# A change to a kernel

A Trainium2 kernel in Tile for eight cores. Each change is traced through the code before it is run; then its result is given, and at the end why.

## The inputs

From the reference program:

~~~python
D_MODEL = 1024
BATCH = 1
SEQ = 512
DEPTH = 1
HEAD_DIM = 64
N_MOBA_HEADS = 6
N_SB_HEADS = 6
N_MEM_HEADS = 4
MOBA_WIDTH = N_MOBA_HEADS * HEAD_DIM
SB_WIDTH = N_SB_HEADS * HEAD_DIM
MEM_WIDTH = N_MEM_HEADS * HEAD_DIM
N_MEM = 256
MOBA_BLOCK = 256
MOBA_TOPK = 3
MOBA_QCHUNK = 64
SB_QBLOCK = 128
N_BUCKETS = 32
MAX_DISTANCE = 128
N_GROUPS = 4
EXPERTS_PER_GROUP = 8
N_EXPERTS = N_GROUPS * EXPERTS_PER_GROUP
EXPERT_TOPK = 2
D_EXPERT = 512
MOE_BLOCK = 256
N_BRANCH = 3
PROJ_WIDTH = 3 * MOBA_WIDTH + 3 * SB_WIDTH + MEM_WIDTH + N_BRANCH * D_MODEL
DEEPNORM_ALPHA = (2.0 * DEPTH) ** 0.25
DEEPNORM_BETA = (8.0 * DEPTH) ** -0.25
LN_EPS = 1e-5
NEG = -1e30
kernel_name = "hybrid_moba_stickbreak_memxattn_hiermoe_deepnorm"
_drawn_inputs = setup_float32
def setup_float32(seed: int = 0) -> dict:
    key = jax.random.key(0)
    ks = jax.random.split(key, 20)
    f32 = jnp.float32
    L, D = DEPTH, D_MODEL
    def nrm(k, shape, scale):
        return jax.random.normal(k, shape, f32) * scale
    return {
        "x": nrm(ks[0], (BATCH, SEQ, D), 1.0),
        "mem": nrm(ks[1], (BATCH, N_MEM, D), 1.0),
        "w_in": nrm(ks[2], (L, D, PROJ_WIDTH), D ** -0.5),
        "w_mem_kv": nrm(ks[3], (L, D, 2 * MEM_WIDTH), D ** -0.5),
        "rel_bias": nrm(ks[4], (N_BUCKETS, N_MOBA_HEADS), 0.5),
        "w_br_moba": nrm(ks[5], (L, MOBA_WIDTH, D), MOBA_WIDTH ** -0.5),
        "w_br_sb": nrm(ks[6], (L, SB_WIDTH, D), SB_WIDTH ** -0.5),
        "w_br_mem": nrm(ks[7], (L, MEM_WIDTH, D), MEM_WIDTH ** -0.5),
        "w_out": nrm(ks[8], (L, D, D), D ** -0.5 * DEEPNORM_BETA),
        "ln1_g": 1.0 + nrm(ks[9], (L, D), 0.02),
        "ln1_b": nrm(ks[10], (L, D), 0.02),
        "w_router_group": nrm(ks[11], (L, D, N_GROUPS), D ** -0.5),
        "b_router_group": nrm(ks[12], (L, N_GROUPS), 0.01),
        "w_router_expert": nrm(ks[13], (L, D, N_EXPERTS), D ** -0.5),
        "b_router_expert": nrm(ks[14], (L, N_EXPERTS), 0.01),
        "w_gate": nrm(ks[15], (L, N_EXPERTS, D, D_EXPERT), D ** -0.5),
        "w_up": nrm(ks[16], (L, N_EXPERTS, D, D_EXPERT), D ** -0.5),
        "w_down": nrm(ks[17], (L, N_EXPERTS, D_EXPERT, D), D_EXPERT ** -0.5 * DEEPNORM_BETA),
        "ln2_g": 1.0 + nrm(ks[18], (L, D), 0.02),
        "ln2_b": nrm(ks[19], (L, D), 0.02),
    }
def setup_float32(seed=0):
    import zlib
    import numpy as np
    out = dict(_drawn_inputs(seed))
    spreads = {}
    factors = {'b_router_group': 7.592, 'b_router_expert': 7.561, 'ln2_g': 2.913, 'ln2_b': 2.842}
    for name, (base, spread) in spreads.items():
        noise = np.random.default_rng([zlib.crc32(name.encode()), seed]).standard_normal(out[name].shape)
        drawn = base * np.exp(spread * noise) if base else spread * noise
        out[name] = __import__('jax').numpy.asarray(drawn.astype(out[name].dtype))
    for name, factor in factors.items():
        out[name] = (out[name] * factor).astype(out[name].dtype)
    return out
def setup_inputs():
    return {k: jnp.asarray(v).astype(jnp.bfloat16) for k, v in setup_float32(0).items()}
~~~

## The kernel

This version passes the check below. Parts that the changes do not touch are left out, as marked.

~~~python
import math
from contextlib import ExitStack
import numpy as np
import ml_dtypes
from concourse import mybir
import concourse.bass as bass
ds = bass.ds
BF = mybir.dt.bfloat16
F32 = mybir.dt.float32
U32 = mybir.dt.uint32
ALU = mybir.AluOpType
ACT = mybir.ActivationFunctionType
AX = mybir.AxisListType
ALPHA = 2.0 ** 0.25
EPS = 1e-5
NEG = -1e30
C = 64
GROUPS = [list(range(8))]
_DBG = None
def input_shard_spec():
    ax = ("core_a", "core_b", "hbm")
    return {
        "w_gate": (None, ax, None, None),
        "w_up": (None, ax, None, None),
        "w_down": (None, ax, None, None),
    }
def _bucket(rel):
    rel = np.maximum(rel, 0)
    relf = np.maximum(rel, 1).astype(np.float32)
    large = 16 + (np.log(relf / np.float32(16)) / np.float32(math.log(8.0)) * np.float32(16)).astype(np.int32)
    return np.where(rel < 16, rel, np.minimum(large, 31))
def _consts():
    i = np.arange(128)
    ident = np.eye(128)
# ... lines 35 to 43 left out
    iot = np.broadcast_to(np.arange(64), (128, 64))
    selh = np.zeros((128, 128))
    selh[0, 0:64] = 1.0
    selh[1, 64:128] = 1.0
    cb = np.concatenate([us, band, iot, selh], axis=1)
    m = np.arange(384)
    rel = m - 127
    oh = np.zeros((33, 384))
    oh[_bucket(rel), m] = (rel >= 0).astype(np.float32)
    oh[31, :] -= 1.0
    oh[32, :] = rel < 0
    pair = (1.0 / 1024) * (i[:, None] % 64 == i[None, :] % 64)
    colg = np.broadcast_to(np.arange(32) // 8, (128, 32))
    io32 = np.broadcast_to(np.arange(32), (128, 32))
    of = np.ones((128, 64))
    eps = np.full((128, 1), EPS / ALPHA ** 2)
    cf = np.concatenate([pair, colg, io32, of, eps], axis=1)
    b = ml_dtypes.bfloat16
    return ca.astype(b), cb.astype(b), oh.astype(b), cf.astype(np.float32)
def dump(nc, name, ap):
    if _DBG is None:
        return
    t = nc.dram_tensor("dbg_" + name, list(ap.shape), ap.dtype, kind="ExternalOutput")
    nc.sync.dma_start(out=t[tuple(slice(None) for _ in ap.shape)], in_=ap)
    _DBG.append("dbg_" + name)
def kernel(tc, ins, outs):
    nc = tc.nc
# ... lines 71 to 75 left out
    bias_d = nc.dram_tensor("bias_row", [384], BF)
    with tc.sbuf_pool(name="wt", bufs=1) as wp, tc.psum_pool(name="ps", bufs=7) as pp, \
            tc.psum_pool(name="wps", bufs=1) as wpp:
        es = ExitStack()
        sp = es.enter_context(tc.sbuf_pool(name="early", bufs=1))
        def ps(name):
            return pp.tile([128, 512], F32, name=name, tag="ps")
        def psb(name):
            return pp.tile([128, 1024], BF, name=name, tag="ps")
        def table(name, after):
            t = nc.scalar.preload_act_table_set(name)
            tc.add_manual_dep(t.ins, after.ins.name,
                              mybir.DependencyInfo(mybir.DependencyClass.NoSync, mybir.DependencyReason.DATA), reason="table order")
        pid = nc.sync.partition_id()
# ... lines 90 to 92 left out
        dum = wp.tile([128, 512], BF, name="dum")
        nc.vector.memset(dum[:], 0.0)
        wps = wpp.tile([128, 512], F32, name="wps")
        def keep_busy(n, w=512):
            for _ in range(n):
                tc.keep_in_program_order(nc.tensor.matmul(wps[:, 0:w], dum[:, 0:128], dum[:, 0:w], start=True, stop=True))
        keep_busy(6)
        ca = wp.tile([128, 6, 128], BF, name="ca")
        cav = ca_d[:, :].rearrange("p (a b) -> p a b", a=6)
        nc.sync.dma_start(out=ca[:, 0, :], in_=cav[:, 0, :])
        IDN, ANT, ONE, NT, NO, NEGM = (ca[:, i, :] for i in range(6))
        win = ins["w_in"][0]
        wmk = ins["w_mem_kv"][0]
        x = sp.tile([128, 4, 1024], BF, name="x", tag="x")
        xv = ins["x"][0].rearrange("(j p) d -> p j d", p=128)
        for j in range(4):
            nc.sync.dma_start(out=x[:, j, :], in_=xv[:, j, :])
        W = sp.tile([128, 8, 3, 2, 64], BF, name="W")
        WM = sp.tile([128, 8, 4, 64], BF, name="WM")
        rb = wp.tile([33, 1], BF, name="rb")
        nc.vector.memset(rb[32:33, :], NEG)
        oh = wp.tile([33, 384], BF, name="oh")
        cb = wp.tile([128, 560], BF, name="cb")
        US = cb[:, 0:128]
        BAND = cb[:, 128:368]
        IOT = cb[:, 368:432]
        SELH = cb[0:2, 432:560]
        cf = wp.tile([128, 257], F32, name="cf")
        PAIR = cf[:, 0:128]
        COLG = cf[0:64, 128:160]
        IO32 = cf[0:64, 160:192]
        ONEF = cf[:, 192:256]
        EPSC = cf[:, 256:257]
        lnr = wp.tile([2, 4, 512], BF, name="lnr")
        WRe = wp.tile([128, 8, 32], BF, name="WRe")
        WRg = wp.tile([128, 8, 4], BF, name="WRg")
        gb = wp.tile([128, 2, 8], BF, name="gb")
        BRb = wp.tile([1, 40], BF, name="BRb")
        nc.gpsimd.memset(BRb[:], NEG)
        xo = sp.tile([64, 1024], BF, name="xo")
        xov = ins["x"][0].rearrange("(j s p) d -> j (s p) d", j=4, p=16)
        small = [(cb[:], cb_d[:, :]), (cf[:], cf_d[:, :])]
        for i, nm in enumerate(("ln1_g", "ln1_b", "ln2_g", "ln2_b")):
            small.append((lnr[:, i, :], ins[nm][0].rearrange("(h d) -> h d", h=2)))
        small += [(BRb[:, 0:4], ins["b_router_group"][0:1, :]), (BRb[:, 8:40], ins["b_router_expert"][0:1, :])]
        small += [(WRg[:], ins["w_router_group"][0].rearrange("(p k) c -> p k c", k=8)),
                  (WRe[:], ins["w_router_expert"][0].rearrange("(p k) c -> p k c", k=8))]
        small += [(gb[:, 0, :], ins["ln1_g"][0].rearrange("(p k) -> p k", k=8)),
                  (gb[:, 1, :], ins["ln1_b"][0].rearrange("(p k) -> p k", k=8))]
        for j in range(4):
            small.append((xo[j * 16:(j + 1) * 16, :], xov[j, ds(pid * 16, 16), :]))
        def few(n):
            for _ in range(min(n, len(small))):
                o, i = small.pop(0)
                nc.sync.dma_start(out=o, in_=i)
        def head_w(t, b):
            o = b * 1152 + t * 384
            nc.sync.dma_start(out=W[:, :, t, b, :],
                              in_=win[:, ds(hab * 64 + o, 64)].rearrange("(k p) c -> p k c", p=128))
        nc.sync.dma_start(out=oh[:], in_=oh_d[:, :])
        nc.sync.dma_start(out=rb[0:32, :], in_=ins["rel_bias"][:, ds(hab, 1)])
        head_w(0, 0)
        head_w(0, 1)
# ... lines 156 to 160 left out
        mem = sp.tile([128, 2, 1024], BF, name="mem")
# ... lines 162 to 169 left out
        WG = sp.tile([128, 8, 384], BF, name="WG")
# ... lines 171 to 173 left out
        WBR = sp.tile([128, 8, 1024], BF, name="WBR")
        wchain = []
        def wdma(out, in_):
            d = nc.sync.dma_start(out=out, in_=in_)
            if len(wchain) >= 4:
                tc.add_manual_dep(d.ins, wchain[-4].ins.name,
                                  mybir.DependencyInfo(mybir.DependencyClass.Sync, mybir.DependencyReason.DATA),
                                  reason="weight prefetch depth")
            wchain.append(d)
# ... lines 183 to 187 left out
        WO = sp.tile([128, 8, 1024], BF, name="WO")
# ... lines 189 to 191 left out
        EW = []
        def load_expert(pool, e):
            g = pool.tile([128, 8, 512], BF, name=f"wg{e}")
            u = pool.tile([128, 8, 512], BF, name=f"wu{e}")
            d = pool.tile([128, 4, 1024], BF, name=f"wd{e}")
# ... lines 197 to 209 left out
        xT = sp.tile([128, 8, 512], BF, name="xT")
# ... lines 211 to 219 left out
        brow = sp.tile([1, 384], BF, name="brow")
        nc.vector.tensor_copy(brow[:], br_ps[0:1, 0:384])
        H = sp.tile([128, 256], BF, name="H")
        bv = brow[:, 0:256]
        nc.scalar.dma_start(out=H[:], in_=bass.AP(bv.tensor, bv.offset, [list(bv.ap[0]), [1, 128], [1, 256]]))
        qT = sp.tile([128, 512], BF, name="qT")
        kTa = sp.tile([128, 512], BF, name="kTa")
        kTb = sp.tile([128, 512], BF, name="kTb")
        V = sp.tile([128, 4, 2, 64], BF, name="V")
        Vm = sp.tile([128, 2, 64], BF, name="Vm")
        qm = sp.tile([128, 512], BF, name="qm")
        km = sp.tile([128, 256], BF, name="km")
# ... lines 232 to 242 left out
        pv = ps("v")
        def vproj(j):
            for k in range(8):
                nc.tensor.matmul(pv[:, j * 128:(j + 1) * 128], xT[:, k, j * 128:(j + 1) * 128],
                                 W[:, k, 2].rearrange("p a c -> p (a c)"), start=(k == 0), stop=(k == 7))
        vproj(0)
        zps = {}
        SPm = sp.tile([128, 4, 512], BF, name="SPm")
        AP = sp.tile([128, 2, 4, 512], BF, name="AP", tag="x")
        AT, Pa = AP[:, 0], AP[:, 1]
        for kc in (3, 2, 1, 0):
            w = 512 - 128 * kc
            z = ps(f"z{kc}")
            nc.tensor.matmul(z[:, 0:w], kTb[:, kc * 128:(kc + 1) * 128], qT[:, kc * 128:512], start=True, stop=False)
            nc.tensor.matmul(z[:, 0:128], IDN, NEGM, start=False, stop=True)
            sp_last = nc.scalar.activation(SPm[:, kc, 0:w], z[:, 0:w], ACT.Softplus)
            zps[kc] = z
        table("exp_and_others", sp_last)
        for j in range(1, 4):
            vproj(j)
        nc.vector.tensor_copy(V[:], pv[:].rearrange("p (j a c) -> p j a c", j=4, a=2))
        def gate(b):
            p = ps("g")
            for k in range(8):
                nc.tensor.matmul(p[:], WG[:, k, b * 128:(b + 1) * 128], xT[:, k, :], start=(k == 0), stop=(k == 7))
            th = sp.tile([128, 512], F32, name="th", bufs=2)
            last = nc.scalar.activation(th[:], p[:], ACT.Tanh, scale=0.5)
            nc.gpsimd.tensor_scalar(GT[:, :, b, :].rearrange("p s (j t) -> p j s t", j=4),
                                    th[:].rearrange("p (j s t) -> p j s t", j=4, s=8), 0.5 / ALPHA, 0.5 / ALPHA,
                                    op0=ALU.mult, op1=ALU.add)
            return last
        GT = sp.tile([128, 8, 3, 64], BF, name="GT")
        mx = sp.tile([128, 4], F32, name="mx")
        nmx = sp.tile([128, 4], F32, name="nmx")
        rs = sp.tile([128, 4], F32, name="rs")
        def moba_scores(qc):
            w = 128 * (qc + 1)
            s = ps("s")
            nc.tensor.matmul(s[:, 0:w], qT[:, qc * 128:(qc + 1) * 128], kTa[:, 0:w], start=True, stop=False)
            k0 = max(0, qc - 1)
            for kc in range(k0, qc + 1):
                nc.tensor.matmul(s[:, kc * 128:(kc + 1) * 128], H[:, (qc - kc) * 128:(qc - kc + 1) * 128], ANT,
                                 start=False, stop=(kc == qc))
            nc.vector.reduce_max(mx[:, qc:qc + 1], s[:, 0:w], axis=AX.X)
            nc.vector.tensor_scalar(nmx[:, qc:qc + 1], mx[:, qc:qc + 1], -1.0, None, op0=ALU.mult)
            nc.scalar.activation(Pa[:, qc, 0:w], s[:, 0:w], ACT.Exp, bias=nmx[:, qc:qc + 1], accum_out=rs[:, qc:qc + 1])
        def sb_sum(kc):
            w = 512 - 128 * kc
            z = zps[kc]
            for k2 in range(3, kc, -1):
                nc.tensor.matmul(z[:, (k2 - kc) * 128:w], NO, SPm[:, k2, 0:512 - 128 * k2], start=False, stop=False, skip_group_check=True)
            nc.tensor.matmul(z[:, 0:w], NT, SPm[:, kc, 0:w], start=False, stop=True, skip_group_check=True)
            nc.scalar.activation(AT[:, kc, 0:w], z[:, 0:w], ACT.Exp)
# ... lines 296 to 303 left out
        mT = sp.tile([128, 8, 256], BF, name="mT")
# ... lines 305 to 327 left out
        Yn = sp.tile([128, 4, 192], BF, name="Yn")
# ... lines 329 to 334 left out
        mm = sp.tile([128, 4], F32, name="mm")
        nmm = sp.tile([128, 4], F32, name="nmm")
        ms = sp.tile([128, 4], F32, name="ms")
        Pm = sp.tile([128, 4, 256], BF, name="Pm")
        for h2 in range(2):
# ... lines 340 to 349 left out
        PTa = sp.tile([128, 4, 512], BF, name="PTa")
# ... lines 351 to 369 left out
        ra = sp.tile([128, 4], F32, name="ra")
# ... lines 371 to 373 left out
        PTm = sp.tile([128, 4, 2, 128], BF, name="PTm")
# ... lines 375 to 385 left out
        rm = sp.tile([128, 4], F32, name="rm")
# ... lines 387 to 390 left out
        Gr = sp.tile([128, 8, 3, 64], BF, name="Gr")
        Yr = sp.tile([64, 3, 8, 64], BF, name="Yr")
        with tc.collective(replica_groups=GROUPS, shared_outs=[Gr[:], Yr[:]], sems=4) as cc:
# ... lines 394 to 396 left out
            for b in range(3):
                if b == 2:
                    last_tanh = gate(b)
                cc.remote_dma_broadcast_einops(Gr[:, :, b, :], GT[:, :, b, :],
                                               remote_sem=cc.sems[1 + b], rearrange="R p S c -> S p R c")
            cc.wait_inc(cc.sems[0], 48, acquire=[Yr[:]])
            for b in range(3):
                cc.wait_inc(cc.sems[1 + b], 16, acquire=[Gr[:, :, b, :]])
        table("natural_log_exp_and_others", last_tanh)
        dump(nc, "Yr", Yr[:])
        dump(nc, "Gr", Gr[:])
        t = psb("ytp")
        for i in range(3):
            nc.tensor.transpose(t[:, i * 64:(i + 1) * 64], Yr[:, 0, 2 * i:2 * i + 2, :].rearrange("p a c -> p (a c)"), IDN[0:64, 0:64])
            nc.tensor.transpose(t[:, (3 + i) * 64:(4 + i) * 64], Yr[:, 1, 2 * i:2 * i + 2, :].rearrange("p a c -> p (a c)"), IDN[0:64, 0:64])
        for i in range(2):
            nc.tensor.transpose(t[:, (6 + i) * 64:(7 + i) * 64], Yr[:, 2, 2 * i:2 * i + 2, :].rearrange("p a c -> p (a c)"), IDN[0:64, 0:64])
        yT = sp.tile([128, 8, 64], BF, name="yT")
        nc.vector.tensor_copy(yT[:], t[:, 0:512].rearrange("p (i t) -> p i t", i=8))
        mg = sp.tile([128, 8, 64], BF, name="mg")
        Gv = Gr[:].rearrange("p r b t -> p (r b) t")
        tm = []
        for b, (i0, i1) in enumerate(((0, 3), (3, 6), (6, 8))):
            p = ps("brp")
            for c in range(8):
                for i in range(i0, i1):
                    nc.tensor.matmul(p[:, c * 64:(c + 1) * 64], WBR[:, i, c * 128:(c + 1) * 128], yT[:, i, :],
                                     start=(i == i0), stop=(i == i1 - 1))
            tb = sp.tile([128, 8, 64], BF, name=f"tb{b}")
            pv = p[:].rearrange("p (c t) -> p c t", c=8)
            if b < 2:
                nc.vector.tensor_tensor(tb[:], pv, Gv[:, b * 8:b * 8 + 8], op=ALU.mult)
                tm.append(tb)
                if b == 1:
                    nc.vector.tensor_tensor(tm[0][:], tm[0][:], tm[1][:], op=ALU.add)
            else:
                for q in range(2):
                    c4 = slice(q * 4, q * 4 + 4)
                    nc.vector.tensor_tensor(tb[:, c4], pv[:, c4], Gv[:, b * 8 + q * 4:b * 8 + q * 4 + 4], op=ALU.mult)
                    nc.vector.tensor_tensor(mg[:, c4], tm[0][:, c4], tb[:, c4], op=ALU.add)
        LN = wp.tile([128, 4, 512], BF, name="LN")
        for i in range(4):
            p = ps("lnp")
            nc.tensor.matmul(p[:], SELH, lnr[:, i, :], start=True, stop=True)
            nc.scalar.copy(LN[:, i, :], p[:])
        WRb = sp.tile([128, 8, 40], BF, name="WRb")
        nc.gpsimd.memset(WRb[:], 0.0)
        nc.gpsimd.tensor_copy(WRb[:, :, 0:4], WRg[:])
        nc.gpsimd.tensor_copy(WRb[:, :, 8:40], WRe[:])
        WRx = wp.tile([128, 8, 40], F32, name="WRx")
        gcb = sp.tile([128, 2, 8, 64], BF, name="gcb")
        nc.gpsimd.tensor_tensor(WRx[:], WRb[:], gb[:, 0, :].unsqueeze(2).to_broadcast([128, 8, 40]), op=ALU.mult)
        for i in range(2):
            nc.gpsimd.tensor_copy(gcb[:, i], gb[:, i, :].unsqueeze(2).to_broadcast([128, 8, 64]))
        p = ps("s12")
        for k in range(8):
            nc.tensor.matmul(p[0:64, 0:40], gcb[:, 0, k, :], WRb[:, k, :], start=(k == 0), stop=(k == 7))
        nc.tensor.matmul(p[0:64, 40:80], ONE[0:1, 0:64], BRb[:], start=True, stop=False)
        for k in range(8):
            nc.tensor.matmul(p[0:64, 40:80], gcb[:, 1, k, :], WRb[:, k, :], start=False, stop=(k == 7))
        S12 = wp.tile([64, 80], F32, name="S12")
        nc.scalar.copy(S12[:], p[0:64, 0:80])
        def ln_begin(src_ps):
            m2 = wp.tile([128, 2], F32, name="m2", bufs=2)
            nc.vector.reduce_sum(m2[:, 0:1], src_ps, axis=AX.X)
            sq = wp.tile([128, 512], BF, name="sq")
            nc.scalar.activation(sq[:], src_ps, ACT.Square, accum_out=m2[:, 1:2])
            return m2
        def ln_sums(src_ps, m2):
            tc.keep_in_program_order(nc.tensor.matmul(sps[:, 0:2], PAIR, m2[:], start=True, stop=True))
        def ln_finish():
            mo = wp.tile([128, 4], F32, name="mo", bufs=2)
            nc.vector.tensor_copy(mo[:, 0:1], sps[:, 0:1])
            nc.vector.scalar_tensor_tensor(mo[:, 2:3], mo[:, 0:1], mo[:, 0:1], sps[:, 1:2], op0=ALU.mult, op1=ALU.subtract)
            nc.scalar.activation(mo[:, 2:3], mo[:, 2:3], ACT.Ln, scale=-1.0, bias=EPSC)
            nc.scalar.activation(mo[:, 3:4], mo[:, 2:3], ACT.Exp, scale=-0.5)
            return mo
        mix = ps("mix")
        for h in range(2):
            nc.tensor.matmul(mix[h * 64:(h + 1) * 64, :], IDN[0:64, 0:64], xo[:, h * 512:(h + 1) * 512], start=True, stop=False,
                             skip_group_check=True)
        for c in range(8):
            for h in range(2):
                nc.tensor.matmul(mix[h * 64:(h + 1) * 64, :], mg[:, c, :], WO[:, c, h * 512:(h + 1) * 512],
                                 start=False, stop=(c == 7), skip_group_check=True)
        msum = ln_begin(mix[:])
        rp = ps("rp")
        sps = ps("sps")
        for k in range(8):
            o = rp[:, k * 64:(k + 1) * 64]
            nc.tensor.matmul(o, xo[:, k:1024:8], IDN[0:64, 0:64], start=True, stop=False)
            for i in range(8):
                nc.tensor.matmul(o, WO[:, i, k:1024:8], mg[:, i, :], start=False, stop=(i == 7))
            if k == 4:
                ln_sums(mix[:], msum)
        es.close()
        es = ExitStack()
        sp = es.enter_context(tc.sbuf_pool(name="late", bufs=1, reuse_waits="tile"))
        load_expert(sp, 3)
        def ln_apply(src_ps, mo, gi, out):
            xr = sp.tile([128, 512], F32, name="xr", bufs=2)
            nc.vector.scalar_tensor_tensor(xr[:], src_ps, mo[:, 0:1], LN[:, gi, :], op0=ALU.subtract, op1=ALU.mult)
            nc.vector.scalar_tensor_tensor(out, xr[:], mo[:, 3:4], LN[:, gi + 1, :], op0=ALU.mult, op1=ALU.add)
            return xr
        rT = sp.tile([128, 8, 64], F32, name="rT")
        nc.scalar.copy(rT[:], rp[:].rearrange("p (k t) -> p k t", k=8))
        lg = ps("lg")
        for k in range(8):
            nc.tensor.matmul(lg[0:64, 0:40], rT[:, k, :], WRx[:, k, :], start=(k == 0), stop=(k == 7))
        x1b = sp.tile([128, 512], BF, name="x1b")
        x1l = sp.tile([128, 512], BF, name="x1l")
        mo = ln_finish()
        xr = ln_apply(mix[:], mo, 0, x1b[:])
        x1 = sp.tile([128, 512], F32, name="x1")
        L = sp.tile([64, 40], F32, name="L")
        nc.vector.scalar_tensor_tensor(L[:], S12[:, 0:40], mo[0:64, 0:1], lg[0:64, 0:40], op0=ALU.mult, op1=ALU.subtract)
        nc.vector.tensor_scalar(ed0 := sp.tile([64, 1], F32, name="nr")[:], mo[0:64, 3:4], -1.0, None, op0=ALU.mult)
        nc.vector.scalar_tensor_tensor(L[:], L[:], ed0, S12[:, 40:80], op0=ALU.mult, op1=ALU.add)
        dump(nc, "L", L[:])
        g8 = sp.tile([64, 8], F32, name="g8")
        gi8 = sp.tile([64, 8], U32, name="gi8")
        nc.vector.max(g8[:], L[:, 0:8])
        nc.vector.max_index(gi8[:], g8[:], L[:, 0:8])
        gf = sp.tile([64, 1], F32, name="gf")
        nc.vector.tensor_copy(gf[:], gi8[:, 0:1])
        gd = sp.tile([64, 4], F32, name="gd")
        nc.vector.tensor_scalar(gd[:], L[:, 0:4], g8[:, 0:1], None, op0=ALU.subtract)
        ge = sp.tile([64, 4], F32, name="ge")
        gs = sp.tile([64, 1], F32, name="gs")
        nc.scalar.activation(ge[:], gd[:], ACT.Exp, accum_out=gs[:])
        Lm = sp.tile([64, 32], F32, name="Lm")
        nc.vector.tensor_scalar(Lm[:], COLG, gf[:], NEG, op0=ALU.not_equal, op1=ALU.mult)
        nc.vector.tensor_tensor(Lm[:], Lm[:], L[:, 8:40], op=ALU.add)
        e8 = sp.tile([64, 8], F32, name="e8")
        ei8 = sp.tile([64, 8], U32, name="ei8")
        nc.vector.max(e8[:], Lm[:])
        nc.vector.max_index(ei8[:], e8[:], Lm[:])
        ef = sp.tile([64, 2], F32, name="ef")
        nc.vector.tensor_copy(ef[:], ei8[:, 0:2])
        ed = sp.tile([64, 4], F32, name="ed")
# ... lines 537 to 539 left out
        wts = sp.tile([64, 2], F32, name="wts")
        nc.vector.reciprocal(wts[:, 0:1], ed[:, 2:3])
        nc.vector.tensor_tensor(wts[:, 1:2], wts[:, 0:1], ed[:, 1:2], op=ALU.mult)
        Gd = sp.tile([64, 32], F32, name="Gd")
        G2 = sp.tile([64, 32], F32, name="G2")
# ... lines 545 to 547 left out
        G4 = sp.tile([128, 4, 4], F32, name="G4")
        X1r = sp.tile([128, 4, 2, 512], BF, name="X1r")
        with tc.collective(replica_groups=GROUPS, shared_outs=[G4[:], X1r[:]], sems=2) as cc:
# ... lines 551 to 554 left out
            cc.remote_dma_broadcast_einops(G4[:], Gd[:], remote_sem=sem2, rearrange="R (j p) (S e) -> S (R p) j e",
                                           sizes={"j": 4, "e": 4})
            cc.wait_inc(sem2, 16, acquire=[G4[:]])
            cc.wait_inc(sem, 32, acquire=[X1r[:]])
        dump(nc, "Gd", Gd[:])
        dump(nc, "G4", G4[:])
        dump(nc, "X1r", X1r[:])
        table("silu_and_others", last_exp)
        Mk = sp.tile([128, 4, 4], BF, name="Mk")
        nc.vector.tensor_scalar(Mk[:], G4[:], 0.0, None, op0=ALU.is_gt)
        CX = sp.tile([128, 4, 4], BF, name="CX")
# ... lines 566 to 572 left out
        ps4 = sp.tile([128, 4, 4], F32, name="ps4")
        nc.vector.tensor_scalar(ps4[:], Mk[:], -1e6, 1e6, op0=ALU.mult, op1=ALU.add)
        nc.vector.tensor_tensor(ps4[:], ps4[:], pos[:, 0:16].rearrange("p (j e) -> p j e", j=4), op=ALU.add)
        G4b = sp.tile([128, 4, 4], BF, name="G4b")
        nc.vector.tensor_copy(G4b[:], G4[:])
        P = sp.tile([128, 4, 4, C], BF, name="P")
# ... lines 579 to 583 left out
        tc.add_manual_dep(x1i.ins, lastP.ins.name, mybir.DependencyInfo(mybir.DependencyClass.NoSync, mybir.DependencyReason.DATA),
                          reason="after dispatch")
        XG = sp.tile([128, 2, 8, 128], BF, name="XG")
        PT = sp.tile([128, 2, 4, 128], BF, name="PT")
        gsl = sp.tile([128, 2], F32, name="gsl")
        Ys = sp.tile([128, 2, 1024], BF, name="Ys")
        for pr in range(2):
            for q2 in range(2):
                p = ps("xg")
                for c4 in range(4):
                    for j in range(4):
                        nc.tensor.matmul(p[:, c4 * 128:(c4 + 1) * 128], X1r[:, j, q2, c4 * 128:(c4 + 1) * 128],
                                         P[:, j, 2 * pr:2 * pr + 2, :].rearrange("p e c -> p (e c)"), start=(j == 0), stop=(j == 3))
                pv = p[:].rearrange("p (c s) -> p c s", c=4)
                if q2 == 0:
                    nc.vector.tensor_copy(XG[:, pr, 0:4, :], pv)
                else:
                    nc.scalar.copy(XG[:, pr, 4:8, :], pv)
            gp = ps("gp")
            for j in range(4):
                nc.tensor.matmul(gp[:, 0:2], P[:, j, 2 * pr:2 * pr + 2, :].rearrange("p e c -> p (e c)"),
                                 G4b[:, j, 2 * pr:2 * pr + 2], start=(j == 0), stop=(j == 3))
            nc.vector.tensor_scalar(gsl[0:64, pr:pr + 1], gp[0:64, 0:1], 1.0 / ALPHA, None, op0=ALU.mult)
            nc.vector.tensor_scalar(gsl[64:128, pr:pr + 1], gp[64:128, 1:2], 1.0 / ALPHA, None, op0=ALU.mult)
            t = psb("ptp")
            for j in range(4):
                nc.tensor.transpose(t[:, j * 128:(j + 1) * 128], P[:, j, 2 * pr:2 * pr + 2, :].rearrange("p e c -> p (e c)"), IDN)
            nc.vector.tensor_copy(PT[:, pr], t[:, 0:512].rearrange("p (j t) -> p j t", j=4))
        for pr in range(2):
            py = [ps("py0"), ps("py1")]
            hs = []
            for e2 in range(2):
                e = pr * 2 + e2
                pg, pu = ps("pg"), ps("pu")
                for (t, w) in ((pg, 0), (pu, 1)):
                    for f in range(4):
                        for k in range(8):
                            nc.tensor.matmul(t[:, f * 64:(f + 1) * 64], EW[e][w][:, k, f * 128:(f + 1) * 128],
                                             XG[:, pr, k, e2 * 64:(e2 + 1) * 64], start=(k == 0), stop=(k == 7))
                sg = sp.tile([128, 256], F32, name="sg", bufs=2)
                nc.scalar.activation(sg[:], pg[:, 0:256], ACT.Silu)
                hh = sp.tile([128, 4, 64], BF, name="hh", bufs=4)
                nc.vector.tensor_tensor(hh[:].rearrange("p f c -> p (f c)"), sg[:], pu[:, 0:256], op=ALU.mult)
                hs.append(hh)
            for h in range(2):
                for f in range(4):
                    for e2 in range(2):
                        nc.tensor.matmul(py[h][e2 * 64:(e2 + 1) * 64, :], hs[e2][:, f, :], EW[pr * 2 + e2][2][:, f, h * 512:(h + 1) * 512],
                                         start=(f == 0), stop=(f == 3))
                if h == 0:
                    nc.vector.tensor_scalar(Ys[:, pr, 0:512], py[0][:], gsl[:, pr:pr + 1], None, op0=ALU.mult)
                else:
                    nc.scalar.activation(Ys[:, pr, 512:1024], py[1][:], ACT.Copy, scale=gsl[:, pr:pr + 1])
        Part = sp.tile([128, 4, 1024], BF, name="Part")
        for j in range(4):
            for h in range(2):
                p = ps("po")
                for pr in range(2):
                    nc.tensor.matmul(p[:], PT[:, pr, j, :], Ys[:, pr, h * 512:(h + 1) * 512], start=(pr == 0), stop=(pr == 1))
                if h == 0:
                    nc.vector.tensor_copy(Part[:, j, 0:512], p[:])
                else:
                    last_cp = nc.scalar.copy(Part[:, j, 512:1024], p[:])
        dump(nc, "Part", Part[:])
        table("natural_log_exp_and_others", last_cp)
        Rr = sp.tile([128, 4, 1024], BF, name="Rr")
        with tc.collective(replica_groups=GROUPS, shared_outs=[Rr[:]], sems=4) as cc:
            for j in range(4):
                cc.remote_dma_broadcast_einops(Rr[:, j, :], Part[:, j, :], remote_sem=cc.sems[j], rearrange="R (S p) d -> S (R p) d")
            for j in range(4):
                cc.wait_inc(cc.sems[j], 16, acquire=[Rr[:, j, :]])
        zf = ps("zf")
        nc.tensor.matmul(zf[:], IDN, x1b[:], start=True, stop=False)
        nc.tensor.matmul(zf[:], IDN, x1l[:], start=False, stop=False)
        for j in range(4):
            for h in range(2):
                o = 112 - (h * 64 + j * 16)
                nc.tensor.matmul(zf[:], BAND[:, o:o + 128], Rr[:, j, h * 512:(h + 1) * 512],
                                 start=False, stop=(j == 3 and h == 1))
        y2 = sp.tile([128, 512], BF, name="y2")
        m2 = ln_begin(zf[:])
        sps = ps("sps")
        ln_sums(zf[:], m2)
        mo2 = ln_finish()
        ln_apply(zf[:], mo2, 2, y2[:])
        F = sp.tile([128, 4, 2, 512], BF, name="F")
        with tc.collective(replica_groups=GROUPS, shared_outs=[F[:]], sems=1) as cc:
            (sem,) = cc.sems
            for h in range(2):
                cc.remote_dma_broadcast_einops(F[:, :, h, :], y2[h * 64:(h + 1) * 64, :], remote_sem=sem,
                                               repeat="R (j p) f -> S (R p) j f", sizes={"j": 4})
            cc.wait_inc(sem, 32, acquire=[F[:]])
        nc.sync.dma_start(out=outs[0][0].rearrange("(j p) (h d) -> p j h d", p=128, h=2), in_=F[:])
        es.close()
~~~

## The check

Each version is built for the chip and then run in the instruction-level simulator with its race detector on. The run must end, and the outputs must be finite and agree with the reference within bounds. A version can fail by a data race, a semaphore race, a deadlock, NaN or inf, wrong values, a read of memory that it has not written, or a refusal by the build. The simulator fills memory that was never written with NaN and refuses most reads of bytes that still belong to an earlier tile. Tile gives a tile its slot at its first write; tiles of one tag take their slots in the order in which the code first writes them, while other ready work may be reordered; a deadlock over slots is found when the kernel is built.

## Change 1, to the kernel above

~~~diff
--- before.py
+++ after.py
@@ -4,6 +4,7 @@
 import ml_dtypes
 from concourse import mybir
 import concourse.bass as bass
+from concourse.libnrt import PhysicalAddress, get_dma_mask_from_physical, logical_to_physical_core_id
 ds = bass.ds
 BF = mybir.dt.bfloat16
 F32 = mybir.dt.float32
@@ -265,11 +266,8 @@
             p = ps("g")
             for k in range(8):
                 nc.tensor.matmul(p[:], WG[:, k, b * 128:(b + 1) * 128], xT[:, k, :], start=(k == 0), stop=(k == 7))
-            th = sp.tile([128, 512], F32, name="th", bufs=2)
-            last = nc.scalar.activation(th[:], p[:], ACT.Tanh, scale=0.5)
-            nc.gpsimd.tensor_scalar(GT[:, :, b, :].rearrange("p s (j t) -> p j s t", j=4),
-                                    th[:].rearrange("p (j s t) -> p j s t", j=4, s=8), 0.5 / ALPHA, 0.5 / ALPHA,
-                                    op0=ALU.mult, op1=ALU.add)
+            last = nc.scalar.activation(GT[:, :, b, :].rearrange("p s (j t) -> p j s t", j=4),
+                                        p[:].rearrange("p (j s t) -> p j s t", j=4, s=8), ACT.Tanh, scale=0.5)
             return last
         GT = sp.tile([128, 8, 3, 64], BF, name="GT")
         mx = sp.tile([128, 4], F32, name="mx")
@@ -412,7 +410,7 @@
         for i in range(2):
             nc.tensor.transpose(t[:, (6 + i) * 64:(7 + i) * 64], Yr[:, 2, 2 * i:2 * i + 2, :].rearrange("p a c -> p (a c)"), IDN[0:64, 0:64])
         yT = sp.tile([128, 8, 64], BF, name="yT")
-        nc.vector.tensor_copy(yT[:], t[:, 0:512].rearrange("p (i t) -> p i t", i=8))
+        nc.vector.tensor_scalar(yT[:], t[:, 0:512].rearrange("p (i t) -> p i t", i=8), 0.5 / ALPHA, None, op0=ALU.mult)
         mg = sp.tile([128, 8, 64], BF, name="mg")
         Gv = Gr[:].rearrange("p r b t -> p (r b) t")
         tm = []
@@ -425,14 +423,14 @@
             tb = sp.tile([128, 8, 64], BF, name=f"tb{b}")
             pv = p[:].rearrange("p (c t) -> p c t", c=8)
             if b < 2:
-                nc.vector.tensor_tensor(tb[:], pv, Gv[:, b * 8:b * 8 + 8], op=ALU.mult)
+                nc.vector.scalar_tensor_tensor(tb[:], Gv[:, b * 8:b * 8 + 8], 1.0, pv, op0=ALU.add, op1=ALU.mult)
                 tm.append(tb)
                 if b == 1:
                     nc.vector.tensor_tensor(tm[0][:], tm[0][:], tm[1][:], op=ALU.add)
             else:
                 for q in range(2):
                     c4 = slice(q * 4, q * 4 + 4)
-                    nc.vector.tensor_tensor(tb[:, c4], pv[:, c4], Gv[:, b * 8 + q * 4:b * 8 + q * 4 + 4], op=ALU.mult)
+                    nc.vector.scalar_tensor_tensor(tb[:, c4], Gv[:, b * 8 + q * 4:b * 8 + q * 4 + 4], 1.0, pv[:, c4], op0=ALU.add, op1=ALU.mult)
                     nc.vector.tensor_tensor(mg[:, c4], tm[0][:, c4], tb[:, c4], op=ALU.add)
         LN = wp.tile([128, 4, 512], BF, name="LN")
         for i in range(4):
@@ -448,6 +446,7 @@
         nc.gpsimd.tensor_tensor(WRx[:], WRb[:], gb[:, 0, :].unsqueeze(2).to_broadcast([128, 8, 40]), op=ALU.mult)
         for i in range(2):
             nc.gpsimd.tensor_copy(gcb[:, i], gb[:, i, :].unsqueeze(2).to_broadcast([128, 8, 64]))
+        keep_busy(4)
         p = ps("s12")
         for k in range(8):
             nc.tensor.matmul(p[0:64, 0:40], gcb[:, 0, k, :], WRb[:, k, :], start=(k == 0), stop=(k == 7))
@@ -471,6 +470,7 @@
             nc.scalar.activation(mo[:, 2:3], mo[:, 2:3], ACT.Ln, scale=-1.0, bias=EPSC)
             nc.scalar.activation(mo[:, 3:4], mo[:, 2:3], ACT.Exp, scale=-0.5)
             return mo
+        keep_busy(3)
         mix = ps("mix")
         for h in range(2):
             nc.tensor.matmul(mix[h * 64:(h + 1) * 64, :], IDN[0:64, 0:64], xo[:, h * 512:(h + 1) * 512], start=True, stop=False,
@@ -503,6 +503,7 @@
         lg = ps("lg")
         for k in range(8):
             nc.tensor.matmul(lg[0:64, 0:40], rT[:, k, :], WRx[:, k, :], start=(k == 0), stop=(k == 7))
+        keep_busy(13)
         x1b = sp.tile([128, 512], BF, name="x1b")
         x1l = sp.tile([128, 512], BF, name="x1l")
         mo = ln_finish()
@@ -609,54 +610,77 @@
             for j in range(4):
                 nc.tensor.transpose(t[:, j * 128:(j + 1) * 128], P[:, j, 2 * pr:2 * pr + 2, :].rearrange("p e c -> p (e c)"), IDN)
             nc.vector.tensor_copy(PT[:, pr], t[:, 0:512].rearrange("p (j t) -> p j t", j=4))
-        for pr in range(2):
-            py = [ps("py0"), ps("py1")]
-            hs = []
-            for e2 in range(2):
-                e = pr * 2 + e2
-                pg, pu = ps("pg"), ps("pu")
-                for (t, w) in ((pg, 0), (pu, 1)):
+        Part = sp.tile([128, 4, 1024], BF, name="Part")
+        Rr = sp.tile([128, 4, 1024], BF, name="Rr")
+        def gate_up(e):
+            p = ps("gu")
+            for w in range(2):
+                for k in range(8):
                     for f in range(4):
-                        for k in range(8):
-                            nc.tensor.matmul(t[:, f * 64:(f + 1) * 64], EW[e][w][:, k, f * 128:(f + 1) * 128],
-                                             XG[:, pr, k, e2 * 64:(e2 + 1) * 64], start=(k == 0), stop=(k == 7))
-                sg = sp.tile([128, 256], F32, name="sg", bufs=2)
-                nc.scalar.activation(sg[:], pg[:, 0:256], ACT.Silu)
-                hh = sp.tile([128, 4, 64], BF, name="hh", bufs=4)
-                nc.vector.tensor_tensor(hh[:].rearrange("p f c -> p (f c)"), sg[:], pu[:, 0:256], op=ALU.mult)
-                hs.append(hh)
+                        o = w * 256 + f * 64
+                        nc.tensor.matmul(p[:, o:o + 64], EW[e][w][:, k, f * 128:(f + 1) * 128],
+                                         XG[:, e // 2, k, (e % 2) * 64:(e % 2) * 64 + 64],
+                                         start=(k == 0), stop=(k == 7), skip_group_check=True)
+            sg = sp.tile([128, 256], F32, name="sg", bufs=2)
+            a = nc.scalar.activation(sg[:], p[:, 0:256], ACT.Silu)
+            hh = sp.tile([128, 4, 64], BF, name="hh", bufs=4)
+            nc.vector.tensor_tensor(hh[:].rearrange("p f c -> p (f c)"), sg[:], p[:, 256:512], op=ALU.mult)
+            return hh, a
+        def down(e, hh, py, h):
+            r = (e % 2) * 64
+            for f in range(4):
+                nc.tensor.matmul(py[r:r + 64, :], hh[:, f, :], EW[e][2][:, f, h * 512:(h + 1) * 512],
+                                 start=(f == 0), stop=(f == 3), skip_group_check=True)
+        def scale(pr, py, h):
+            o = h * 512
+            nc.vector.tensor_scalar(Ys[:, pr, o:o + 256], py[:, 0:256], gsl[:, pr:pr + 1], None, op0=ALU.mult)
+            nc.scalar.activation(Ys[:, pr, o + 256:o + 512], py[:, 256:512], ACT.Copy, scale=gsl[:, pr:pr + 1])
+        def back(pr, j, h, p):
+            nc.tensor.matmul(p[:], PT[:, pr, j, :], Ys[:, pr, h * 512:(h + 1) * 512], start=(pr == 0), stop=(pr == 1),
+                             skip_group_check=True)
+        h0, _ = gate_up(0)
+        h1, _ = gate_up(1)
+        for h in range(2):
+            py = ps("py")
+            for e, hh in ((0, h0), (1, h1)):
+                down(e, hh, py, h)
+            scale(0, py, h)
+        h2, _ = gate_up(2)
+        acc = [ps("acc") for j in range(4)]
+        for j in range(4):
+            back(0, j, 0, acc[j])
+        h3, last_silu = gate_up(3)
+        table("natural_log_exp_and_others", last_silu)
+        pys = [ps("py0"), ps("py1")]
+        for h in range(2):
+            down(2, h2, pys[h], h)
+        with tc.collective(replica_groups=GROUPS, shared_outs=[Rr[:]], sems=4) as cc:
             for h in range(2):
-                for f in range(4):
-                    for e2 in range(2):
-                        nc.tensor.matmul(py[h][e2 * 64:(e2 + 1) * 64, :], hs[e2][:, f, :], EW[pr * 2 + e2][2][:, f, h * 512:(h + 1) * 512],
-                                         start=(f == 0), stop=(f == 3))
+                down(3, h3, pys[h], h)
+                scale(1, pys[h], h)
+                for j in range(4):
+                    back(1, j, h, acc[j])
+                    o = Part[:, j, h * 512:(h + 1) * 512]
+                    if j % 2 == 0:
+                        nc.vector.tensor_copy(o, acc[j][:])
+                    else:
+                        nc.scalar.copy(o, acc[j][:])
+                        cc.remote_dma_broadcast_einops(Rr[:, j - 1:j + 1, h * 512:(h + 1) * 512],
+                                                       Part[:, j - 1:j + 1, h * 512:(h + 1) * 512],
+                                                       remote_sem=cc.sems[h * 2 + j // 2], rearrange="R (S p) j d -> S (R p) j d")
                 if h == 0:
-                    nc.vector.tensor_scalar(Ys[:, pr, 0:512], py[0][:], gsl[:, pr:pr + 1], None, op0=ALU.mult)
-                else:
-                    nc.scalar.activation(Ys[:, pr, 512:1024], py[1][:], ACT.Copy, scale=gsl[:, pr:pr + 1])
-        Part = sp.tile([128, 4, 1024], BF, name="Part")
-        for j in range(4):
+                    acc = [ps("acc") for j in range(4)]
+                    for j in range(4):
+                        back(0, j, 1, acc[j])
             for h in range(2):
-                p = ps("po")
-                for pr in range(2):
-                    nc.tensor.matmul(p[:], PT[:, pr, j, :], Ys[:, pr, h * 512:(h + 1) * 512], start=(pr == 0), stop=(pr == 1))
-                if h == 0:
-                    nc.vector.tensor_copy(Part[:, j, 0:512], p[:])
-                else:
-                    last_cp = nc.scalar.copy(Part[:, j, 512:1024], p[:])
+                for q in range(2):
+                    cc.wait_inc(cc.sems[h * 2 + q], 16, acquire=[Rr[:, 2 * q:2 * q + 2, h * 512:(h + 1) * 512]])
         dump(nc, "Part", Part[:])
-        table("natural_log_exp_and_others", last_cp)
-        Rr = sp.tile([128, 4, 1024], BF, name="Rr")
-        with tc.collective(replica_groups=GROUPS, shared_outs=[Rr[:]], sems=4) as cc:
-            for j in range(4):
-                cc.remote_dma_broadcast_einops(Rr[:, j, :], Part[:, j, :], remote_sem=cc.sems[j], rearrange="R (S p) d -> S (R p) d")
-            for j in range(4):
-                cc.wait_inc(cc.sems[j], 16, acquire=[Rr[:, j, :]])
         zf = ps("zf")
         nc.tensor.matmul(zf[:], IDN, x1b[:], start=True, stop=False)
         nc.tensor.matmul(zf[:], IDN, x1l[:], start=False, stop=False)
-        for j in range(4):
-            for h in range(2):
+        for h in range(2):
+            for j in range(4):
                 o = 112 - (h * 64 + j * 16)
                 nc.tensor.matmul(zf[:], BAND[:, o:o + 128], Rr[:, j, h * 512:(h + 1) * 512],
                                  start=False, stop=(j == 3 and h == 1))
@@ -666,12 +690,25 @@
         ln_sums(zf[:], m2)
         mo2 = ln_finish()
         ln_apply(zf[:], mo2, 2, y2[:])
-        F = sp.tile([128, 4, 2, 512], BF, name="F")
+        F = sp.tile([128, 8, 512], BF, name="F")
         with tc.collective(replica_groups=GROUPS, shared_outs=[F[:]], sems=1) as cc:
             (sem,) = cc.sems
-            for h in range(2):
-                cc.remote_dma_broadcast_einops(F[:, :, h, :], y2[h * 64:(h + 1) * 64, :], remote_sem=sem,
-                                               repeat="R (j p) f -> S (R p) j f", sizes={"j": 4})
-            cc.wait_inc(sem, 32, acquire=[F[:]])
-        nc.sync.dma_start(out=outs[0][0].rearrange("(j p) (h d) -> p j h d", p=128, h=2), in_=F[:])
+            for arm in tc.SwitchCoreId([mybir.EngineType.Pool], n=128):
+                r = arm.logical % 8
+                base = arm.logical - r
+                dst = PhysicalAddress.from_phys(logical_to_physical_core_id(base, arm.node_id_4), node_id=arm.node_id_4)
+                mask = get_dma_mask_from_physical(arm.pa.phys, dst.phys)
+                cc.remote_dma(F[:, r, :], y2[:], remote_sem=sem, pid=dst.pnc, routing_id=dst.rid, dma_engine_mask=mask)
+                if r == 0:
+                    total = 0
+                    for q in range(8):
+                        src = logical_to_physical_core_id(base + q, arm.node_id_4)
+                        total += bin(get_dma_mask_from_physical(src, dst.phys)).count("1")
+                    cc.wait_inc(sem, total, acquire=[F[:]])
+        for h in range(2):
+            for j in range(4):
+                o = h * 64 + j * 16
+                eng = nc.sync if h == 0 else nc.scalar
+                eng.dma_start(out=outs[0][0][j * 128:(j + 1) * 128, h * 512:(h + 1) * 512].rearrange("(r p) d -> p r d", p=16),
+                              in_=F[o:o + 16])
         es.close()
~~~

### Trace

1. Hunks in order.
   - Import of three libnrt names.
   - `gate`: `th` removed, Tanh written straight into `GT[:, :, b, :]`.
   - `yT`: scaled by `0.5 / ALPHA`.
   - Branch products: `(Gv + 1) * pv`.
   - `keep_busy(4)`, `(3)`, `(13)`: more writes to `wps`.
   - Expert part: `gate_up` puts gate and up in one `ps` tile with k outside f; `down`, `scale` and `back` are split; `acc` takes four banks twice; `Rr` has four semaphores, now per (h, pair of j).
   - `zf`: loops swapped.
   - `F`: now `[128, 8, 512]`, gathered by `remote_dma` to the core with r = 0, with one wait and eight output DMAs.

2. Gates. Output and input both have shape p, j=4, s=8, t=16. The input is fp32 in PSUM and the output is bf16 in SBUF, so ScalarE may do this. The old value was (tanh+1)·0.5/ALPHA times y; the new one is (tanh+1) times y·0.5/ALPHA. The factor reaches all eight `yT` chunks, hence all three branches. `scalar_tensor_tensor` has `Gv` in SBUF and `pv` in PSUM, so only one PSUM tensor input. Is anything counted twice? No: the gpsimd instruction that held the old factor is gone. The sums agree up to rounding.

3. `keep_busy`. The extra matmuls write `wps`, a pool of its own with bufs=1, and no one reads it. With bufs=7 for `ps`, eight banks are in use. No live group shares that bank, so its `start=True` clears nothing of value.

4. `gate_up(0)`, by hand. `p` is one 2 KiB bank: 512 fp32 columns. For w=0, k=0 the four matmuls have `start=(k == 0)` true.
   - f=0 clears the bank's bits, writes columns 0-63, sets their bits.
   - f=1 clears the bank's bits again, columns 0-63 included, and writes 64-127.
   - f=2 clears and writes 128-191.
   - f=3 clears and writes 192-255. Only these columns now have the bit set.

   All outputs cover 128 partitions, so all four quadrants are affected each time. The Trainium skill's PSUM page states that a first matmul clears bits over the whole bank times the written quadrants, and that two groups open there cannot both use it.

5. Do the later trips repair this? At k=1, `start` is false. For f=0 the bits of 0-63 are clear, so the product overwrites the k=0 partial and sets the bits. The same happens at f=1 and f=2. For f=3 the bit is set, so it adds. At k=4 and k=7 all four regions add. The result is the sum of k=1..7 for f=0,1,2 and k=0..7 for f=3.

6. w=1 starts after w=0 is complete. Its f=0 start clears the bits of 0-255 but leaves the data, which nothing accumulates onto again. Columns 256-447 then lose k=0 in the same way and 448-511 keep it. The before-code had k innermost, so each group closed before the next start. `skip_group_check=True` removes a complaint about the open groups, and does not alter the bits.

7. Size of the loss. For 384 of 512 hidden features, both gate and up lack 128 of 1024 contraction terms. For roughly independent terms that is an error near sqrt(1/8), about 35% of each pre-activation's spread. It enters `silu(g)*u`, every one of the four local experts on every core, then w_down. The expert output is smaller than the residual, yet not negligible, and ln2_g is enlarged by 2.913. All values stay finite.

8. `down`. Experts 2·pr and 2·pr+1 write partitions 0-63 and 64-127: different quadrants of one bank. Can the start of `down(3, ...)` clear the bits of `down(2, ...)`? The zero region is limited to written quadrants, so no. f runs 0..3 contiguously per output.

9. `scale`. VectorE reads `py[:, 0:256]` and ScalarE reads `py[:, 256:512]`, one bank. Unordered, that would collide. Tile's bank tracker serializes two engines on the same bank within a tensor, which closes it. Output halves of `Ys` are disjoint and cover 512 columns per h.

10. `back` and slots. Tag order: gu0, gu1, py, py, gu2, acc0-3, gu3, py0, py1, acc'0-3, zf, sps. Slots wanted at once: acc0-3, gu3, py0, py1 make seven of seven. acc'0 needs a slot: acc0's `tensor_copy` precedes it in code, as do the reads of gu3 and py0. acc'3 can follow acc3's copy. No wait points forward. Each acc has one start (pr=0) and one stop (pr=1), one group over the entire bank, so the interruption by other banks loses nothing. `Ys[:, 0, 512:]` is written by `scale(0, py, 1)` before acc' reads it.

11. `Rr`. Sends go out at j=1 and j=3 for each h, after both copies of the pair: indices 0,1 then 2,3. Waits use h·2+q with 16 each, and the acquired regions tile `Rr` exactly. In `zf` the single start is on `x1b`, the stop falls on h=1, j=3, which is last. Offsets `o` are unchanged: 112 at (0,0), 0 at (1,3).

12. Table move. The preload follows `last_silu`; later ScalarE work is Copy, which every set contains. The preload is ordered after the silu of expert 3; expert 2's silu first writes the earlier tile of tag `sg`, so it comes before that one.

13. Final gather. `y2` partition h·64+j·16+p goes to `F[:, r, :]`; the output row is j·128+r·16+p, matching `xo`. The source `F[o:o+16]` is p=16, r=8, d=512, and so is the destination. Eight DMAs cover 512 rows times 1024 columns. Does `total` match? It sums the mask bits of all eight sources toward the destination, the same function each sender uses; whether each set bit gives one increment cannot be read from the printed lines.

14. On cores with r≠0 nothing writes `F`, yet their output DMAs read it. Is this a failure? Those cores store unwritten bytes into their own `outs`. Whether the comparison takes these cores' outputs is not in the printed code, nor is the treatment by the collective of `shared_outs`. It remains a possible NaN or unwritten read, whereas step 5 holds on every schedule and on core 0 too.

15. Weighing. Race, slot deadlock and semaphore suspicions in the expert part closed. The certain fault is the interleaving of four start-flagged groups in one bank: the k=0 terms of f=0..2 are dropped for gate and up. It raises no error and would appear as finite, wrong numbers at the comparison. The unwritten `F` on seven cores is second, depending on what is checked. The forecast is wrong values.

Verdict before the run: it gives wrong values (chance of passing: 4 in 100).

### Result

The version read memory that it had not written, or went out of bounds.

~~~text
concourse.bass_interp.WorkerFailure: Worker process crashed during simulation: 2 (exit code 1), 3 (exit code 1), 4 (exit code 1), 5 (exit code 1), 6 (exit code 1), 7 (exit code 1), 8 (exit code 1)
Worker 2 raised RuntimeError: Attempt to read data for sbuf tensor F_1457 (id: 125) accessed memory that's potentially conflicting with
- qm_291 (line 231, id: 42)
- km_292 (line 232, id: 43)
- SPm_325 (line 251, id: 44)
- GT_369 (line 272, 
~~~

## Trying a fix

Step 14 found this: workers 2 to 8 read `F_1457`, filled only where `r == 0`, over bytes of `qm_291` to `GT_369`; there the message is cut. Every core stores `F`, so each needs all eight slices. Step 5's interleaved starts are mended too.

~~~diff
--- before.py
+++ after.py
@@ -616,6 +616,6 @@
             p = ps("gu")
             for w in range(2):
-                for k in range(8):
-                    for f in range(4):
+                for f in range(4):
+                    for k in range(8):
                         o = w * 256 + f * 64
                         nc.tensor.matmul(p[:, o:o + 64], EW[e][w][:, k, f * 128:(f + 1) * 128],
@@ -694,16 +694,6 @@
         with tc.collective(replica_groups=GROUPS, shared_outs=[F[:]], sems=1) as cc:
             (sem,) = cc.sems
-            for arm in tc.SwitchCoreId([mybir.EngineType.Pool], n=128):
-                r = arm.logical % 8
-                base = arm.logical - r
-                dst = PhysicalAddress.from_phys(logical_to_physical_core_id(base, arm.node_id_4), node_id=arm.node_id_4)
-                mask = get_dma_mask_from_physical(arm.pa.phys, dst.phys)
-                cc.remote_dma(F[:, r, :], y2[:], remote_sem=sem, pid=dst.pnc, routing_id=dst.rid, dma_engine_mask=mask)
-                if r == 0:
-                    total = 0
-                    for q in range(8):
-                        src = logical_to_physical_core_id(base + q, arm.node_id_4)
-                        total += bin(get_dma_mask_from_physical(src, dst.phys)).count("1")
-                    cc.wait_inc(sem, total, acquire=[F[:]])
+            cc.remote_dma_broadcast_einops(F[:], y2[:], remote_sem=sem, repeat="R p f -> S p R f")
+            cc.wait_inc(sem, 16, acquire=[F[:]])
         for h in range(2):
             for j in range(4):
~~~

One push from each of eight senders adds 2 at every receiver, so the count of 16 covers all of `F` on every core before the eight output DMAs read it. With `k` innermost, each gate or up region finishes before the next start clears the bank's bits. The new risk is the `repeat` pattern, which places R in a free dimension as the `Gr` broadcast does with `rearrange`. Races that the crash hid are possible, but a pass is likely. Chance of passing: 86 in 100.

The patched version passed the check.

The run confirms that `F` filled on every core ends the refusal; it was not run on a chip. The patch cures that fault but gives up the gather to one core. Storing `F` only on the core with `r == 0` would also remove the refused reads; that was not run, and the printed lines do not show whether the check takes the other cores' outputs. No run tested the `gate_up` swap alone. "workers 2 to 8 read `F_1457`": only worker 2's error is printed.

## Why change 1 failed

The deciding rule, refusal of a read of bytes that still belong to an earlier tile, comes from the check's description. `cc.wait_inc` in the `r == 0` arm declares a count and writes no bytes. Before the change, `repeat="R (j p) f -> S (R p) j f"` pushed each half to every core, so `F` was filled wherever it was stored. On a chip the seven cores would store stale bytes, while core 0 is sent all eight slices.

The trace in hindsight. Step 14 reached the place: "On cores with r≠0 nothing writes `F`, yet their output DMAs read it." It then asked whether the comparison takes these cores' outputs. That does not matter: the check refuses the read itself, before any comparison. The unguarded DMAs stand outside the arms, so step 15 should have ranked this first. Calling it dependent on what is checked was wrong. Step 12's "later ScalarE work is Copy" is false too: after the preload ScalarE also runs the Square of `ln_begin` and the Ln and Exp of `ln_finish`, but this had no part in the failure.

The bit arithmetic of steps 4 to 6 is sound by the PSUM zero-region rule in the Trainium skill, and its numbers recount correctly. The crash came before any comparison, and the patched version swaps the `gate_up` loops together with the repair of `F`, so no run shows the wrong values by themselves.

To carry over. When a broadcast becomes a gather to one core, list on every other core each later read of the destination tile, and check that something wrote those bytes there through that tile, not through an earlier one; a read refused by the simulator fails before any output is compared.
